# A change to a kernel

A Trainium2 kernel in Tile. Each change is traced through the code before it is run; then its result is given, and at the end why.

## The inputs

From the reference program:

~~~python
D_MODEL = 1024
BATCH = 1
SEQ = 512
DEPTH = 1
CHUNK = 64
LEFT_CHUNKS = 8
BAND = LEFT_CHUNKS + 1
EPS = 1e-5
D_FF = 2816
SSD_HEADS = 16
SSD_HEAD_DIM = 64
SSD_INNER = SSD_HEADS * SSD_HEAD_DIM
SSD_GROUPS = 2
SSD_STATE = 128
CONV_WIDTH = 4
CONV_DIM = SSD_INNER + 2 * SSD_GROUPS * SSD_STATE
ATT_HEADS = 8
ATT_HEAD_DIM = 64
ATT_INNER = ATT_HEADS * ATT_HEAD_DIM
MAX_REL = 256
MIX_WIDTH = SSD_INNER + ATT_INNER
PROJ_DIM = SSD_INNER + CONV_DIM + SSD_HEADS + 3 * ATT_INNER
kernel_name = "hybrid_ssd_chunkattn_macaron_block"
_drawn_inputs = setup_inputs
def setup_inputs(seed: int = 0) -> dict:
    key = jax.random.key(seed)
    ks = jax.random.split(key, 24)
    def nrm(k, shape, scale):
        return jax.random.normal(k, shape, jnp.float32) * scale
    def gain(k, n):
        return 1.0 + nrm(k, (DEPTH, n), 0.02)
    u = jax.random.uniform(ks[10], (DEPTH, SSD_HEADS), jnp.float32)
    dt0 = jnp.exp(u * (np.log(0.1) - np.log(0.001)) + np.log(0.001))
    dt_bias = dt0 + jnp.log(-jnp.expm1(-dt0))
    a_log = jnp.log(jax.random.uniform(ks[11], (DEPTH, SSD_HEADS), jnp.float32, 1.0, 16.0))
    return {
        "x": nrm(ks[0], (BATCH, SEQ, D_MODEL), 1.0),
        "ffn1_norm": gain(ks[1], D_MODEL),
        "ffn1_w_gate": nrm(ks[2], (DEPTH, D_MODEL, D_FF), D_MODEL ** -0.5),
        "ffn1_w_up": nrm(ks[3], (DEPTH, D_MODEL, D_FF), D_MODEL ** -0.5),
        "ffn1_w_down": nrm(ks[4], (DEPTH, D_FF, D_MODEL), D_FF ** -0.5),
        "mix_norm": gain(ks[5], D_MODEL),
        "w_in": nrm(ks[6], (DEPTH, D_MODEL, PROJ_DIM), D_MODEL ** -0.5),
        "conv_w": nrm(ks[7], (DEPTH, CONV_WIDTH, CONV_DIM), CONV_WIDTH ** -0.5),
        "conv_b": nrm(ks[8], (DEPTH, CONV_DIM), 0.02),
        "dt_bias": dt_bias,
        "a_log": a_log,
        "d_skip": 1.0 + nrm(ks[12], (DEPTH, SSD_HEADS), 0.1),
        "ssd_norm": gain(ks[13], SSD_INNER),
        "rel_bias": nrm(ks[14], (DEPTH, ATT_HEADS, 2 * MAX_REL + 1), 0.1),
        "w_out": nrm(ks[15], (DEPTH, MIX_WIDTH, D_MODEL), MIX_WIDTH ** -0.5),
        "ffn2_norm": gain(ks[16], D_MODEL),
        "ffn2_w_gate": nrm(ks[17], (DEPTH, D_MODEL, D_FF), D_MODEL ** -0.5),
        "ffn2_w_up": nrm(ks[18], (DEPTH, D_MODEL, D_FF), D_MODEL ** -0.5),
        "ffn2_w_down": nrm(ks[19], (DEPTH, D_FF, D_MODEL), D_FF ** -0.5),
        "final_norm": 1.0 + nrm(ks[20], (D_MODEL,), 0.02),
    }
def setup_inputs(seed=0):
    import zlib
    import numpy as np
    out = dict(_drawn_inputs(seed))
    spreads = {}
    factors = {'ffn1_norm': 5.128,
     'mix_norm': 2.827,
     'conv_b': 13.781,
     'ssd_norm': 25.174,
     'rel_bias': 24.893,
     'ffn2_norm': 22.628,
     'final_norm': 25.744,
     'd_skip': 36.316}
    for name, (base, spread) in spreads.items():
        noise = np.random.default_rng([zlib.crc32(name.encode()), seed]).standard_normal(out[name].shape)
        drawn = base * np.exp(spread * noise) if base else spread * noise
        out[name] = __import__('jax').numpy.asarray(drawn.astype(out[name].dtype))
    for name, factor in factors.items():
        out[name] = (out[name] * factor).astype(out[name].dtype)
    return out
~~~

## The kernel

This version passes the check below. Parts that the changes do not touch are left out, as marked.

~~~python
from contextlib import ExitStack
import concourse.bass as bass
import concourse.tile as tile
from concourse import mybir
from concourse._compat import with_exitstack
from concourse.masks import make_identity
F32 = mybir.dt.float32
F32R = mybir.dt.float32r
I32 = mybir.dt.int32
AF = mybir.ActivationFunctionType
ALU = mybir.AluOpType
P = 128
SEQ = 512
D = 1024
KD = D // P
DFF = 2816
NF = DFF // P
EPS = 1e-5
NH = 16
HD = 64
AH = 8
NC = SEQ // P
NEG = -3.0e38
# ... lines 24 to 26 left out
NL = 3
C_F1, C_MIX, C_F2, C_FIN, C_SSD = 0, 8, 16, 24, 32
C_CW, C_CB, C_DS, C_DTB, C_AL = 40, 88, 100, 108, 124
NPAR = 140
@with_exitstack
def hybrid_block(ctx: ExitStack, tc, xT, par, wgu1, wd1, win, wdt, wv, wo, rbt, wgu2, wd2, out):
    nc = tc.nc
    V, S, G, T = nc.vector, nc.scalar, nc.gpsimd, nc.tensor
    pool = ctx.enter_context(tc.tile_pool(name="sb", bufs=1))
    psp = ctx.enter_context(tc.tile_pool(name="ps", bufs=1, space=bass.MemoryType.PSUM))
    uid = [0]
    def sb(tag, shape, dt=F32, bufs=1):
        uid[0] += 1
        return pool.tile(shape, dt, tag=tag, name=f"{tag}_{uid[0]}", bufs=bufs)
    def mmps():
        uid[0] += 1
        return psp.tile([P, SEQ], F32, tag="mm", name=f"mm_{uid[0]}", bufs=3)
    def aux():
        uid[0] += 1
        return psp.tile([P, SEQ], F32, tag="aux", name=f"aux_{uid[0]}", bufs=5)
    def f(ap):
        return ap.bitcast(F32)
# ... lines 49 to 62 left out
    cst = sb("s48", [P, 3, P], F32R)
    gt, onl = cst[:, 0], cst[:, 1:3]
    G.affine_select(out=tri, in_=ones, pattern=[[1, P]], base=0, channel_multiplier=-1,
                    compare_op=ALU.is_ge, fill=0.0)
    gtf = sb("fa", [P, P], bufs=3)
    G.affine_select(out=gtf, in_=ones, pattern=[[-1, P]], base=-1, channel_multiplier=1,
                    compare_op=ALU.is_ge, fill=0.0)
# ... lines 70 to 74 left out
    S.copy(out=onl, in_=onf)
    def load(dram, n, c):
        raw = sb("raw", [P, n, c], bufs=4)
        nc.sync.dma_start(out=raw, in_=dram)
        return raw
    def wsplit(src):
        hi = sb("whi", list(src.shape), F32R, bufs=4)
        S.copy(out=hi, in_=src)
        lo = sb("wlo", list(src.shape), F32R, bufs=4)
        V.tensor_tensor(out=lo, in0=src, in1=f(hi), op=ALU.subtract)
        return hi, lo
    class Job:
        def __init__(self, split, *moves):
            self.split, self.moves, self.parts = split, list(moves), None
        def move(self, ahead, force=False):
            while self.moves and (force or ahead <= self.moves[0][0]):
                lead, after, fn = self.moves[0]
                if after and after.parts is None:
                    assert not force
                    return
                fn()
                self.moves.pop(0)
    class Stream:
        def __init__(self):
            self.jobs, self.done, self.used, self.look = [], 0, 0, 3
        def add(self, dram, n, c):
            sub = SEQ // c
            raw = []
            jobs = []
            for a in range(0, n, sub):
                moves = [(5, None, lambda: raw.append(load(dram, n, c)))] if a == 0 else []
                jobs.append(Job(lambda a=a: wsplit(raw[0][:, a:min(n, a + sub)]), *moves))
            self.jobs += jobs
        def get(self):
            i = self.used
            self.used += 1
            while self.done < min(len(self.jobs), i + 1 + self.look):
                job = self.jobs[self.done]
                job.move(0, True)
                job.parts = job.split()
                self.done += 1
            for n in range(self.done, min(len(self.jobs), i + 12)):
                self.jobs[n].move(n - i)
            return self.jobs[i].parts
    ws = Stream()
    def mm3(ps, sh, sl, mh, ml, start, stop, skip=False):
        T.matmul(ps, lhsT=sh, rhs=mh, start=start, stop=False, skip_group_check=skip)
        T.matmul(ps, lhsT=sh, rhs=ml, start=False, stop=False, skip_group_check=skip)
        T.matmul(ps, lhsT=sl, rhs=mh, start=False, stop=stop, skip_group_check=skip)
    def split_act(src, wcol, hi, lo):
        S.activation(out=hi, in_=src, func=AF.Copy, scale=wcol)
        V.scalar_tensor_tensor(out=lo, in0=src, scalar=wcol, in1=f(hi), op0=ALU.mult, op1=ALU.subtract)
    def add_squares(acc, src, first, eng=None):
        if first:
            S.activation(out=acc, in_=src, func=AF.Square)
        else:
            sq = sb("fh", [P, SEQ], bufs=2)
            S.activation(out=sq, in_=src, func=AF.Square)
            (eng or V).tensor_tensor(out=acc, in0=acc, in1=sq, op=ALU.add)
    def rsqrt_tiny(v, n):
        t = sb("rq_t", [P, n], I32)
        V.tensor_scalar(out=t, in0=v.bitcast(I32), scalar1=1, scalar2=None, op0=ALU.logical_shift_right)
        y = sb("rq_y", [P, n], I32)
        V.tensor_scalar(out=y, in0=t, scalar1=-1.0, scalar2=float(0x5F3759DF), op0=ALU.mult, op1=ALU.add)
        yf = y.bitcast(F32)
        for i in range(3):
            q = sb("rq_q", [P, n])
            V.tensor_tensor(out=q, in0=yf, in1=yf, op=ALU.mult)
            r = sb("rq_r", [P, n])
            V.scalar_tensor_tensor(out=r, in0=q, scalar=-0.5, in1=v, op0=ALU.mult, op1=ALU.mult)
            y2 = sb(f"rq_o{i % 2}", [P, n])
            V.scalar_tensor_tensor(out=y2, in0=r, scalar=1.5, in1=yf, op0=ALU.add, op1=ALU.mult)
            yf = y2
        return yf
    def rstd_rows(ps, m, n):
        v = sb("rq_v", [P, m])
        V.tensor_scalar(out=v, in0=ps[:, 0:m], scalar1=1.0 / n, scalar2=EPS, op0=ALU.mult, op1=ALU.add)
        return rsqrt_tiny(v, m)
    def rstd_begin(acc, n):
        ps = aux()
        for t in range(NC):
            T.matmul(ps[:, t:t + 1], lhsT=acc[:, t * P:(t + 1) * P], rhs=ones[:, 0:1], start=True, stop=True)
        r = rstd_rows(ps, NC, n)
        return diag_parts(r, NC, sb("s51", [P, NC, P], F32R), sb("acc", [P, NC, P], F32R)), r
    def diag_parts(r, n, dh, dl):
        W3 = [P, n, P]
        rh = sb("rq_h", [P, n], F32R)
        V.tensor_copy(out=rh, in_=r)
        rl = sb("rq_t", [P, n])
        V.tensor_tensor(out=rl, in0=r, in1=f(rh), op=ALU.subtract)
        for d, c in ((dh, f(rh)), (dl, rl)):
            V.tensor_tensor(out=d, in0=ident.unsqueeze(1).broadcast_to(W3), in1=c.unsqueeze(2).broadcast_to(W3),
                            op=ALU.mult)
        return dh, dl
    def spread(ps, dg):
        for n, d in enumerate(dg):
            T.matmul(ps, lhsT=onesr, rhs=d.rearrange("p a b -> p (a b)"), start=(n == 0), stop=(n == 1))
    def rstd_end(dg):
        pb = aux()
        spread(pb, dg)
        rs = sb("rstd", [P, SEQ], bufs=2)
        S.copy(out=rs, in_=pb)
        return rs
    def xw_pair(k):
        t = sb(f"xw{k}", [P, 2, SEQ], F32R)
        return t[:, 0], t[:, 1]
    def xw_tiles():
        p = [xw_pair(k) for k in range(KD)]
        return [hi for hi, _ in p], [lo for _, lo in p]
    wide = {}
    GROUPS = {22: 8, 36: 4, 40: 4, 44: 4, 52: 4}
    def group(i):
        for g, n in GROUPS.items():
            if g <= i < g + n:
                return g
        return None
    def wide_tile(g, dt=F32R):
        if g not in wide or wide[g][0] != dt:
            wide[g] = dt, sb(f"s{g}", [P, GROUPS[g], SEQ], dt)
        return wide[g][1]
    def slot(i, shape=None, dt=F32R):
        g = group(i)
        if g is not None:
            t = wide_tile(g, dt)[:, i - g]
            if shape:
                t = t[:, 0:shape[1] * shape[2]].rearrange("p (a b) -> p a b", a=shape[1])
            return t
        return sb(f"s{i}", shape or [P, SEQ], dt)
    def xw_slot(k):
        return lambda: xw_pair(k)
    HS = SEQ // 2
    LO, HI = slice(0, HS), slice(HS, SEQ)
    ND = NF // 2
    HSLOT = (22, 26, 36, 44)
    BLOCKS = ((0, 4), (4, 8), (8, 11))
    turn = [0]
    def usplit(src):
        i = turn[0] % 4
        turn[0] += 1
        hi = sb(f"xw{2 * i}", list(src.shape), F32R)
        S.copy(out=hi, in_=src)
        lo = sb(f"xw{2 * i + 1}", list(src.shape), F32R)
        V.tensor_tensor(out=lo, in0=src, in1=f(hi), op=ALU.subtract)
        return hi, lo
    def program(n_last):
        out = [("P", p, d) for p, d in (("A11", 0), ("A21", 0), ("A12", 0), ("P5", 1), ("P1", 1), ("A22", 0), ("P6", 1),
                                        ("P2", 1), ("P7", 1))]
        for d in range(2, ND):
            out += [("P", p, e) for p, e in (("P5", d), ("P1", d), ("P3", d - 1), ("P4", d - 1), ("P6", d), ("P2", d),
                                             ("P7", d))]
            for n in range(2):
                if d == BLOCKS[n][1]:
                    out += [("D", n, o, c) for o in range(KD) for c in range(2)]
        out += [("D", 2, 0, 0), ("P", "P3", ND - 1), ("P", "P4", ND - 1), ("D", 2, 1, 0), ("D", 2, 0, 1), ("D", 2, 1, 1)]
        return out + [("D", 2, o, c) for o in range(2, KD - n_last) for c in range(2)]
    def ffn_weights(wgu, wd, n_last=0):
        bufs, jobs = {}, {}
        def view(d):
            if d not in bufs:
                t = wide_tile((40, 52)[d // 2 % 2], F32)[:, 2 * (d % 2):2 * (d % 2) + 2]
                bufs[d] = t.rearrange("p a (k c) -> p a k c", c=P)
            return bufs[d]
        def plain(key, src):
            def go():
                bufs[key] = sb("raw", [P, 2, 4, P], bufs=4)
                nc.sync.dma_start(out=bufs[key], in_=src)
            return go
        def first(d):
            return lambda: nc.sync.dma_start(out=view(d), in_=wgu[d, 2])
        def more(get, src):
            return lambda: G.dma_start(out=get(), in_=src, accum_op=ALU.add)
        for step in program(n_last):
            if step[0] == "P":
                p, d = step[1:]
                sum_ = lambda d=d: view(d)
                A = wgu[d]
                if p[0] == "A":
                    n = ("A11", "A12", "A21", "A22").index(p)
                    j = Job(lambda p=p: usplit(bufs[p]), (5, None, plain(p, A[n])))
                elif p == "P1":
                    j = Job(lambda d=d: usplit(bufs["g", d]), (5, None, plain(("g", d), A[0])))
                elif p == "P2":
                    j = Job(lambda d=d: usplit(bufs["g2", d]), (4, None, plain(("g2", d), A[1])))
                elif p == "P4":
                    j = Job(lambda d=d: usplit(bufs["u2", d]), (4, None, plain(("u2", d), A[3])))
                elif p == "P5":
                    j = Job(lambda d=d: usplit(view(d)), (10, jobs.get(("P3", d - 4)), first(d)),
                            (7, None, more(sum_, A[3])))
                elif p == "P6":
                    j = Job(lambda d=d: usplit(view(d)), (6, jobs["P5", d], more(sum_, A[0])))
                elif p == "P7":
                    j = Job(lambda d=d: usplit(bufs["g", d]), (6, jobs["P1", d], more(lambda d=d: bufs["g", d], A[2])))
                else:
                    j = Job(lambda d=d: usplit(view(d)), (6, jobs["P6", d], more(sum_, A[1])))
                jobs[p, d] = j
                ws.jobs.append(j)
            else:
                n, o, c = step[1:]
                if c == 0:
                    a, b = 2 * BLOCKS[n][0], 2 * BLOCKS[n][1]
                    at = len(ws.jobs)
                    ws.add(wd[o, :, a:b, :], b - a, P)
                    late = ws.jobs.pop() if (n, o) in ((2, 0), (2, 1)) else None
                    if late:
                        jobs["late", o] = late
                elif ("late", o) in jobs and n == 2:
                    ws.jobs.append(jobs["late", o])
    class XCombos:
        def __init__(self, wcol):
            self.wcol = wcol
            it = iter(list(range(4, 22)) + list(range(30, 36)))
            two = lambda: (slot(next(it)), slot(next(it)))
            self.b1, self.b2, self.t23 = [[two() for _ in range(4)] for _ in range(3)]
            self.xw = wide_tile(22, F32)
        def half(self, t, j):
            return [p[:, (j % 2) * HS:(j % 2 + 1) * HS] for p in t[j // 2]]
        def col(self, k):
            return pt[:, self.wcol + k:self.wcol + k + 1]
        def base(self, src, k):
            split_act(src, self.col(k), *(self.b1 + self.b2)[k])
        def weigh(self, src, k):
            if k < 4:
                S.activation(out=self.xw[:, k], in_=src, func=AF.Copy, scale=self.col(k))
            else:
                V.tensor_scalar(out=self.xw[:, k], in0=src, scalar1=self.col(k), scalar2=None, op0=ALU.mult)
        def sum1(self):
            x1 = self.xw[:, 0:4]
            V.tensor_tensor(out=x1[:, :, LO], in0=x1[:, :, LO], in1=x1[:, :, HI], op=ALU.subtract)
        def sums23(self):
            x1, x2 = self.xw[:, 0:4], self.xw[:, 4:8]
            V.tensor_tensor(out=x1[:, :, HI], in0=x2[:, :, HI], in1=x1[:, :, HI], op=ALU.subtract)
            V.scalar_tensor_tensor(out=x2[:, :, HI], in0=x2[:, :, HI], scalar=-1.0, in1=x1[:, :, LO], op0=ALU.mult,
                                   op1=ALU.subtract)
        def sum4(self):
            x2 = self.xw[:, 4:8]
            V.scalar_tensor_tensor(out=x2[:, :, LO], in0=x2[:, :, HI], scalar=-1.0, in1=x2[:, :, LO], op0=ALU.mult,
                                   op1=ALU.subtract)
        def split(self, d, src):
            S.copy(out=d[0], in_=src)
            V.tensor_tensor(out=d[1], in0=src, in1=f(d[0]), op=ALU.subtract)
        def parts1(self):
            for k in range(4):
                self.split([p[:, HI] for p in self.b1[k]], self.xw[:, k, LO])
        def two(self, dst):
            return [p.rearrange("p (a b) -> p a b", a=2) for p in dst]
        def parts23(self, k):
            self.split(self.two(self.t23[k]), self.xw[:, k::4, HI])
        def parts4(self):
            self.t4 = [(slot(2 * i), slot(2 * i + 1)) for i in range(2)]
            for i in range(2):
                self.split(self.two(self.t4[i]), self.xw[:, 4 + 2 * i:6 + 2 * i, LO])
        def moving(self, p, k):
            if p == "P4":
                return self.half(self.t4, k)
            if p[0] == "A":
                return (self.b1, self.b2)[p in ("A12", "A22")][k]
            t, h = {"P1": (self.b1, LO), "P5": (self.b1, HI), "P2": (self.b2, LO), "P3": (self.b2, HI),
                    "P6": (self.t23, HI), "P7": (self.t23, LO)}[p]
            return [a[:, h] for a in t[k]]
    def ffn(xc, early, after, last=None, n_last=0):
        st = {}
        hh, hl = {}, {}
        rs = []
        early = early(rs)
        def h_tiles(d):
            q = HSLOT[d % 4]
            th, tl = [wide_tile(group(q))[:, i - group(q):i - group(q) + 2] for i in (q, q + 2)]
            for j in range(2):
                hh[2 * d + j], hl[2 * d + j] = th[:, j], tl[:, j]
            return th, tl
        def plain(p):
            if not st:
                st["A1"], st["A2"] = [mmps(), mmps()], [aux(), aux()]
            wh, wl = ws.get()
            for k in range(4):
                for j in range(2):
                    mm3(st["A" + p[1]][j], wh[:, j, k], wl[:, j, k], *xc.moving(p, k), p[2] == "1" and k == 0,
                        p[2] == "2" and k == 3)
        def plain_end():
            th, tl = h_tiles(0)
            for j in range(2):
                a = sb("fa", [P, SEQ], bufs=3)
                V.tensor_tensor(out=a, in0=st["A1"][j], in1=rs[0], op=ALU.mult)
                s = sb("fs", [P, SEQ], bufs=2)
                S.activation(out=s, in_=a, func=AF.Silu)
                V.tensor_tensor(out=s, in0=s, in1=rs[1], op=ALU.mult)
                h = sb("fh", [P, SEQ], bufs=2)
                V.scalar_tensor_tensor(out=h, in0=st["A2"][j], scalar=-1.0, in1=s, op0=ALU.mult, op1=ALU.mult)
                S.copy(out=th[:, j], in_=h)
                V.tensor_tensor(out=tl[:, j], in0=h, in1=f(th[:, j]), op=ALU.subtract)
            del st["A1"], st["A2"]
        def run(p, d):
            if d not in st:
                st[d] = dict(X=mmps(), L=aux(), H=aux(), c=slot(49 + 2 * (d % 2), None, F32))
            e = st[d]
            wh, wl = ws.get()
            ps = e[{"P2": "L", "P5": "H", "P3": "H"}.get(p, "X")]
            for j in range(2):
                for k in range(4):
                    mh, ml = xc.moving(p, k)
                    for n, (sw, m) in enumerate(((wh, mh), (wh, ml), (wl, mh))):
                        T.matmul(ps[:, j * HS:(j + 1) * HS], lhsT=sw[:, j, k], rhs=m,
                                 start=(p in ("P1", "P2", "P5") and j == 0 and k == 0 and n == 0),
                                 stop=(k == 3 and n == 2), skip_group_check=True)
            if p == "P1":
                e["a"] = sb("fa", [P, SEQ], bufs=3)
                S.copy(out=e["a"], in_=ps)
            elif p == "P6":
                e["b"] = sb("fu", [P, SEQ], bufs=2)
                S.copy(out=e["b"], in_=ps)
            elif p == "P7":
                S.copy(out=e["c"], in_=ps)
                V.tensor_tensor(out=e["a"], in0=e["L"], in1=e["a"], op=ALU.add)
                V.tensor_tensor(out=e["c"], in0=e["H"], in1=e["c"], op=ALU.add)
            elif p == "P3":
                V.tensor_tensor(out=e["b"], in0=e["H"], in1=e["b"], op=ALU.add)
                e["s"] = []
                for t, h in (("a", LO), ("b", HI)):
                    g = e[t].rearrange("p (j a) -> p j a", j=2)
                    V.tensor_tensor(out=g, in0=g, in1=rs[0][:, h].unsqueeze(1).broadcast_to([P, 2, HS]), op=ALU.mult)
                    s = sb("fs", [P, SEQ], bufs=2)
                    S.activation(out=s, in_=e[t], func=AF.Silu)
                    s3 = s.rearrange("p (j a) -> p j a", j=2)
                    V.tensor_tensor(out=s3, in0=s3, in1=rs[1][:, h].unsqueeze(1).broadcast_to([P, 2, HS]), op=ALU.mult)
                    e["s"].append(s)
            elif p == "P4":
                th, tl = h_tiles(d)
                for u, s, h in ((ps, e["s"][0], LO), (e["c"], e["s"][1], HI)):
                    t = sb("fh", [P, SEQ], bufs=2)
                    V.tensor_tensor(out=t, in0=u, in1=s, op=ALU.mult)
                    t3 = t.rearrange("p (j a) -> p j a", j=2)
                    S.copy(out=th[:, :, h], in_=t3)
                    V.tensor_tensor(out=tl[:, :, h], in0=t3, in1=f(th[:, :, h]), op=ALU.subtract)
                del st[d]
        def add(o, ps):
            V.tensor_tensor(out=x[:, o], in0=x[:, o], in1=ps, op=ALU.add)
        pss = {}
        for i, step in enumerate(program(n_last)):
            if step[0] == "P":
                if step[1][0] == "A":
                    plain(step[1])
                else:
                    run(*step[1:])
                if next(early, None):
                    plain_end()
                continue
            n, o, c = step[1:]
            if c == 0:
                pss[o] = mmps()
            a, b = 2 * BLOCKS[n][0], 2 * BLOCKS[n][1]
            wh, wl = ws.get()
            for k in range(a + 4 * c, min(a + 4 * c + 4, b)):
                mm3(pss[o], wh[:, (k - a) % 4], wl[:, (k - a) % 4], hh[k], hl[k], k == a, k == b - 1)
            if c == 1:
                add(o, pss[o])
                if n == 2:
                    after(o)
        if last:
            a, b = 2 * BLOCKS[2][0], 2 * BLOCKS[2][1]
            last([hh[k] for k in range(a, b)], [hl[k] for k in range(a, b)])
    x2, accs = [], []
    def after1(o):
        if o == 0:
            x2.extend(xw_tiles())
            accs.append(sb("acc", [P, SEQ]))
        split_act(x[:, o], pt[:, C_MIX + o:C_MIX + o + 1], x2[0][o], x2[1][o])
        add_squares(accs[0], x[:, o], o == 0)
    ffn_weights(wgu1, wd1)
    raw0 = sb("raw", [P, 2, 4, P], bufs=4)
    for n in range(2):
        nc.sync.dma_start(out=x[:, 2 * n], in_=xT[:, 2 * n])
        nc.sync.dma_start(out=raw0[:, :, 2 * n:2 * n + 2], in_=wgu1[0, 0, :, :, 2 * n:2 * n + 2])
        nc.sync.dma_start(out=x[:, 2 * n + 1], in_=xT[:, 2 * n + 1])
    ws.jobs[1].move(0, True)
    nc.sync.dma_start(out=x[:, 4:6], in_=xT[:, 4:6])
    ws.jobs[2].move(0, True)
    nc.sync.dma_start(out=x[:, 6:8], in_=xT[:, 6:8])
    S.dma_start(out=dtw, in_=wdt)
    dwb = sb("s50", [P, 2, KD, 32], F32R)
    dw, dw0 = dwb[:, 0], dwb[:, 1]
    G.memset(f(dw0), 0.0)
    xc1 = XCombos(C_F1)
    def first_unit():
        turn[0] = 1
        hi, lo = [sb(f"xw{i}", [P, 2, 4, P], F32R) for i in range(2)]
        for n in range(2):
            xc1.base(x[:, 2 * n], 2 * n)
            k = slice(2 * n, 2 * n + 2)
            S.copy(out=hi[:, :, k], in_=raw0[:, :, k])
            V.tensor_tensor(out=lo[:, :, k], in0=raw0[:, :, k], in1=f(hi[:, :, k]), op=ALU.subtract)
            xc1.base(x[:, 2 * n + 1], 2 * n + 1)
        return hi, lo
    ws.jobs[0] = Job(first_unit)
    def rstd_both(rs, dg):
        pb = aux()
        spread(pb, dg)
        for scale in (1.0, -0.5):
            r = sb("rstd", [P, SEQ], bufs=2)
            S.activation(out=r, in_=pb, func=AF.Copy, scale=scale)
            rs.append(r)
    def early(xc, rs, acc, squares):
        for k in range(KD):
            xc.weigh(x[:, k], k)
        xc.sum1()
        ws.look = max(ws.look, 2)
        yield
        xc.parts1()
        squares(range(0, 4))
        ws.look = 3
        yield
        xc.sums23()
        for k in range(4):
            xc.parts23(k)
        squares(range(4, KD))
        yield
        dg, _ = rstd_begin(acc, D)
        yield
        xc.sum4()
        yield
        rstd_both(rs, dg)
        yield True
        xc.parts4()
        yield
    def early1(rs):
        for k in range(4, 8):
            xc1.base(x[:, k], k)
        yield
        acc = sb("acc", [P, SEQ])
        yield from early(xc1, rs, acc, lambda ks: [add_squares(acc, x[:, k], k == 0, G) for k in ks])
        S.copy(out=dw[:, :, 0:16], in_=dtw)
        S.copy(out=dw0[:, :, 0:16], in_=dtw)
        V.tensor_tensor(out=dw[:, :, 16:32], in0=dtw, in1=f(dw[:, :, 0:16]), op=ALU.subtract)
        yield
    ws.look = 1
    ffn(xc1, early1, after1)
    xh, xl = x2
    ZT, XT, BT, CT, QT, KT = 0, 8, 16, 18, 20, 24
    order = []
    for g in range(2):
        order += [BT + g, CT + g] + [XT + 4 * g + i for i in range(4)]
    for t in FILL1 + FILL2:
        order += ['v'] if t == 'v' else [ZT + int(t[1])] if t[0] == 'z' else [QT + int(t[1]), KT + int(t[1])]
    for t in order:
        if t == 'v':
            for i in range(4):
                ws.add(wv[:, 2 * i:2 * i + 2, :], 2, SEQ)
        else:
            ws.add(win[t], KD, P)
    for o in range(KD):
        ws.add(wo[o, :, 0:8, :], 8, P)
    for o in range(0, KD, 2):
        ws.add(wo[o:o + 2, :, 8:12, :].rearrange("o p k c -> p o k c"), 2, 4 * P)
    def proj_gen(ah, al, done):
        ps = mmps()
        for k in range(KD):
            if k % 4 == 0:
                wh, wl = ws.get()
            mm3(ps, wh[:, k % 4], wl[:, k % 4], ah[k], al[k], k == 0, k == KD - 1)
            if k % 2 == 1 and k < KD - 1:
                yield
        done(ps)
        yield
    def conv(ci, dst, ps):
        u = sb("fa", [P, SEQ], bufs=3)
        V.tensor_tensor(out=u, in0=ps, in1=rs, op=ALU.mult)
        y = sb("fs", [P, SEQ], bufs=2)
        def cw(j):
            return pt[:, C_CW + 12 * j + ci:C_CW + 12 * j + ci + 1]
# ... lines 543 to 549 left out
    def bc(g):
        tiles = [slot(8 + 4 * g + i, None, F32) for i in range(2)]
        gens = [proj_gen(xh, xl, lambda ps, i=i: conv(8 + 2 * i + g, tiles[i], ps)) for i in range(2)]
        for i in (0, 0, 0, 1, 1, 1, 0, 1):
            next(gens[i], None)
            yield
        bf.append(tiles[0])
        cf.append(tiles[1])
# ... lines 558 to 561 left out
        th = slot(10 + 4 * g, [P, NC - 1, P], F32)
# ... lines 563 to 569 left out
        V.tensor_tensor(out=t, in0=pa.rearrange("p (c l) -> p c l", c=NC),
                        in1=tri.unsqueeze(1).broadcast_to([P, NC, P]), op=ALU.mult)
        cbm.append(t)
    Y = [slot(i, None, F32) for i in range(8)]
    def gate(i, ps):
        a = sb("fa", [P, SEQ], bufs=3)
        V.tensor_tensor(out=a, in0=ps, in1=rs, op=ALU.mult)
        z = sb("fs", [P, SEQ], bufs=2)
        S.activation(out=z, in_=a, func=AF.Silu)
        V.tensor_tensor(out=Y[i], in0=Y[i], in1=z, op=ALU.mult)
        add_squares(acc3, Y[i], i == 0)
# ... lines 581 to 599 left out
        V.tensor_tensor(out=xd.rearrange("p (h d) -> p h d", h=8), in0=pa.rearrange("p (h d) -> p h d", h=8),
                        in1=dt[:, c, heads].unsqueeze(2).broadcast_to([P, 8, HD]), op=ALU.mult)
# ... lines 602 to 605 left out
    def ssd_mask(st):
# ... lines 607 to 609 left out
        for q in range(2):
# ... lines 611 to 614 left out
            E = slot(40 + q, None, F32)
# ... lines 616 to 650 left out
        py = aux()
# ... lines 652 to 697 left out
        V.scalar_tensor_tensor(out=a, in0=ps, scalar=(-(HD ** -0.5), 1.0)[n], in1=rs, op0=ALU.mult, op1=ALU.mult)
# ... lines 699 to 716 left out
    def qk_gen(j):
        for n in range(2):
            yield from proj_gen(xh, xl, lambda ps: do_qk(j, n, ps))
    def fill_by(names):
        for t in names:
            if t == 'v':
                yield from do_v()
            elif t[0] == 'z':
                yield from proj_gen(xh, xl, lambda ps: gate(int(t[1]), ps))
            else:
                yield from qk_gen(int(t[1]))
    def fill1():
        yield from bc(1)
        for i in range(4, 8):
            yield from proj_gen(xh, xl, lambda ps: conv(i, Y[i], ps))
        yield from fill_by(FILL1)
    class Filler:
        def __init__(self, gen, total, slots):
            self.gen, self.rate, self.due = gen, total / slots, 0.0
        def __call__(self):
            self.due += self.rate
            while self.due >= 0.5:
                self.due -= 1.0
                next(self.gen, None)
# ... lines 741 to 745 left out
    for _ in range(3):
        next(bc0)
    dg, r = rstd_begin(accs[0], D)
    rcol = sb("rcol", [P, NC])
    V.tensor_copy(out=rcol, in_=r)
    for _ in range(3):
        next(bc0)
    rs = rstd_end(dg)
    acc3 = sb("acc", [P, SEQ])
    dtr = slot(44, None, F32)
    V.tensor_tensor(out=dtr[0:32], in0=ps[0:32], in1=rs[0:32], op=ALU.mult)
# ... lines 757 to 763 left out
    V.tensor_tensor(out=v0, in0=pa4[:, :, 0:16], in1=pt[:, C_DTB:C_DTB + 16].unsqueeze(1).broadcast_to(W4), op=ALU.add)
    vv = dtt[:, 1]
    V.tensor_tensor(out=vv, in0=v0, in1=pa4[:, :, 16:32], op=ALU.add)
    ab = dtt[:, 2]
    V.scalar_tensor_tensor(out=ab, in0=vv, scalar=-1.0, in1=vv, op0=ALU.mult, op1=ALU.max)
# ... lines 769 to 771 left out
    V.tensor_scalar(out=d2, in0=e, scalar1=2.0, scalar2=None, op0=ALU.add)
    r2 = dtt[:, 5]
    V.reciprocal(out=r2, in_=d2)
    zr = dtt[:, 6]
    V.tensor_tensor(out=zr, in0=e, in1=r2, op=ALU.mult)
    z2 = dtt[:, 7]
    V.tensor_tensor(out=z2, in0=zr, in1=zr, op=ALU.mult)
    hs = sb("dt8", W4)
    V.tensor_scalar(out=hs, in0=z2, scalar1=2.0 / 17.0, scalar2=None, op0=ALU.mult)
    for n in (15, 13, 11, 9, 7, 5, 3):
        V.scalar_tensor_tensor(out=hs, in0=hs, scalar=2.0 / n, in1=z2, op0=ALU.add, op1=ALU.mult)
    lp = dtt[:, 2]
    V.scalar_tensor_tensor(out=lp, in0=hs, scalar=2.0, in1=zr, op0=ALU.add, op1=ALU.mult)
    dt = sb("dt9", W4)
    V.scalar_tensor_tensor(out=dt, in0=vv, scalar=0.0, in1=lp, op0=ALU.max, op1=ALU.add)
# ... lines 787 to 789 left out
    V.scalar_tensor_tensor(out=dtA, in0=dt, scalar=-1.0, in1=ea.unsqueeze(1).broadcast_to(W4), op0=ALU.mult, op1=ALU.mult)
    dah = sb("dt11", W4, F32R)
    V.tensor_copy(out=dah, in_=dtA)
    dal = sb("dt12", W4, F32R)
    V.tensor_tensor(out=dal, in0=dtA, in1=f(dah), op=ALU.subtract)
    cd = sb("dt13", W4)
    dout = sb("dt14", W4)
    for _ in bc0:
        pass
    for i in range(4):
        for _ in proj_gen(xh, xl, lambda ps: conv(i, Y[i], ps)):
# ... lines 801 to 829 left out
    for _ in fill.gen:
        pass
    ath, atl = [], []
    def bias_tile(hd):
        traw = sb("fu", [P, SEQ], bufs=2)
        S.dma_start(out=traw, in_=rbt[hd])
        tb = sb("fh", [P, SEQ], bufs=2)
        G.tensor_scalar(out=tb, in0=traw, scalar1=-1.0, scalar2=None, op0=ALU.mult)
        G.memset(tb[0:HD, SEQ - HD:SEQ], -NEG)
        return tb
# ... lines 840 to 850 left out
        V.tensor_tensor_reduce(out=sc[:, 0:w], in0=psx[:, 0:w], in1=st["tb"][:, SEQ - w:SEQ], scale=1.0,
                               scalar=3.0e38, op0=ALU.add, op1=ALU.min, accum_out=mn)
# ... lines 853 to 856 left out
        V.reciprocal(out=ri, in_=sm)
        V.tensor_scalar(out=pr[:, 0:w], in0=pr[:, 0:w], scalar1=ri, scalar2=None, op0=ALU.mult)
# ... lines 859 to 865 left out
        for n, (t, src) in enumerate(((wide_tile(36), None), (wide_tile(40), wide_tile(36)))):
# ... lines 867 to 887 left out
        V.tensor_tensor(out=t[rows], in0=po[rows], in1=t[rows], op=ALU.add)
        S.copy(out=ath[j][rows], in_=t[rows])
        V.tensor_tensor(out=atl[j][rows], in0=t[rows], in1=f(ath[j][rows]), op=ALU.subtract)
    def fill2():
        dg, _ = rstd_begin(acc3, D)
        gh, gl = [], []
        total = 8 * len(FILL2)
        for n, _ in enumerate(fill_by(FILL2)):
# ... lines 896 to 902 left out
            yield
        def done(o, ps):
            t = sb("fa", [P, SEQ], bufs=3)
            V.tensor_tensor(out=t, in0=ps, in1=rs3, op=ALU.mult)
            V.tensor_tensor(out=x[:, o], in0=x[:, o], in1=t, op=ALU.add)
        for o in range(KD):
            yield from proj_gen(gh, gl, lambda ps: done(o, ps))
    steps = [dict(hd=hd, i=i) for hd in range(AH) for i in (3, 2, 1, 0)]
    fill = Filler(fill2(), RATE2, 2 * len(steps))
    LAG, VLAG = 2, 1
    for n in range(len(steps) + LAG + VLAG):
        if n < len(steps):
            st = steps[n]
            st["tb"] = bias_tile(st["hd"]) if st["i"] == 3 else steps[n - 1]["tb"]
            att_scores(st)
        m = n - LAG - VLAG
        if m >= 0 and steps[m]["i"] == 0:
            att_values(steps[m]["hd"])
        m = n - LAG
        if 0 <= m < len(steps):
            att_transpose(steps[m])
            fill()
        fill()
    for _ in fill.gen:
        pass
    ffn_weights(wgu2, wd2, NL)
    xc3 = XCombos(C_F2)
    accs.append(sb("acc", [P, SEQ]))
    for o in range(KD):
        wh, wl = ws.get()
        ps = mmps()
        for k in range(4):
            a = slice(k * P, (k + 1) * P)
            mm3(ps, wh[:, 0, a], wl[:, 0, a], ath[k], atl[k], k == 0, k == 3)
        V.tensor_tensor(out=x[:, o], in0=x[:, o], in1=ps, op=ALU.add)
        xc3.base(x[:, o], o)
        add_squares(accs[1], x[:, o], o == 0, G)
    def early2(rs):
        yield
        yield from early(xc3, rs, accs[1], lambda ks: None)
    def after2(o):
        if o == 0:
            accs.append(sb("acc", [P, SEQ]))
        add_squares(accs[2], x[:, o], o == 0)
        S.activation(out=x[:, o], in_=x[:, o], func=AF.Copy, scale=pt[:, C_FIN + o:C_FIN + o + 1])
        if o == 0:
            S.activation(out=sb("rq_o0", [P, 1]), in_=ones[:, 0:1], func=AF.Sqrt)
    def last2(hh, hl):
        n_k = len(hh)
        a = 2 * BLOCKS[2][0]
        wt = []
        for n, o in enumerate(range(KD - NL, KD)):
            raw = load(wd2[o, :, a:a + n_k, :], n_k, P)
            hi, lo = [sb(f"xw{i}", [P, n_k, P], F32R) for i in (2 * n, 2 * n + 1)]
            S.copy(out=hi, in_=raw)
            V.tensor_tensor(out=lo, in0=raw, in1=f(hi), op=ALU.subtract)
            wt.append((hi, lo))
        H = SEQ // 2
        sq = sb("fh", [P, SEQ], bufs=2)
        for half in range(2):
            ts_ = slice(half * H, half * H + H)
            for n, o in enumerate(range(KD - NL, KD)):
                ps = mmps()
                hi, lo = wt[n]
# ... lines 967 to 990 left out
            V.scalar_tensor_tensor(out=r, in0=q, scalar=-0.5, in1=v, op0=ALU.mult, op1=ALU.mult)
            rs = sb("rq_o0", [P, 2])
            V.scalar_tensor_tensor(out=rs, in0=r, scalar=1.5, in1=y, op0=ALU.add, op1=ALU.mult)
            dg = sb("fa", [P, 2, P], bufs=3)
            V.tensor_tensor(out=dg, in0=ident.unsqueeze(1).broadcast_to([P, 2, P]),
                            in1=rs.unsqueeze(2).broadcast_to([P, 2, P]), op=ALU.mult)
            pb = aux()
            T.matmul(pb[:, 0:H], lhsT=ones, rhs=dg.rearrange("p a b -> p (a b)"), start=True, stop=True)
            for k0, k1 in ((0, 3), (3, 6), (6, 8)):
                V.tensor_tensor(out=x[:, k0:k1, ts_], in0=x[:, k0:k1, ts_],
                                in1=pb[:, 0:H].unsqueeze(1).broadcast_to([P, k1 - k0, H]), op=ALU.mult)
                (nc.sync if k0 != 3 else S).dma_start(out=out[:, k0:k1, ts_], in_=x[:, k0:k1, ts_])
    ffn(xc3, early2, after2, last=last2, n_last=NL)
def _layout(i):
    import numpy as np
    g = {k: np.asarray(v) for k, v in i.items()}
    a = {}
    def tiles(w):
        K, M = w.shape
        return np.ascontiguousarray(w.reshape(K // P, P, M // P, P).transpose(2, 1, 0, 3))
    def cols(v):
        return v.reshape(-1, P).T
    a["xT"] = np.ascontiguousarray(g["x"][0].T.reshape(KD, P, SEQ).transpose(1, 0, 2))
    rep = lambda v: np.broadcast_to(v[None, :], (P, v.shape[0]))
    a["par"] = np.ascontiguousarray(np.concatenate(
        [cols(g["ffn1_norm"][0]), cols(g["mix_norm"][0]), cols(g["ffn2_norm"][0]), cols(g["final_norm"]),
         cols(g["ssd_norm"][0])] + [cols(g["conv_w"][0, j]) for j in range(4)] +
        [cols(g["conv_b"][0]), cols(np.repeat(g["d_skip"][0], HD)), rep(g["dt_bias"][0]), rep(g["a_log"][0])], axis=1))
    for n in (1, 2):
        a[f"wgu{n}"] = np.ascontiguousarray(np.concatenate(
            [tiles(g[f"ffn{n}_w_{w}"][0]).reshape(NF // 2, 2, P, 2, 4, P).transpose(0, 3, 2, 1, 4, 5)
             for w in ("gate", "up")], axis=1))
        a[f"wd{n}"] = tiles(g[f"ffn{n}_w_down"][0])
    w = g["w_in"][0]
    a["win"] = tiles(np.concatenate([w[:, 0:2560], w[:, 2576:3600]], axis=1))
    a["wdt"] = np.ascontiguousarray(w[:, 2560:2576].reshape(KD, P, 16).transpose(1, 0, 2))
    a["wv"] = np.ascontiguousarray(w[:, 3600:4112].reshape(KD, P, SEQ).transpose(1, 0, 2))
    a["wo"] = tiles(g["w_out"][0])
    rel = np.clip(np.arange(P)[:, None] + 384 - np.arange(SEQ)[None, :], -256, 256) + 256
    a["rbt"] = np.ascontiguousarray(g["rel_bias"][0][:, rel])
    return a
_ORDER = ["xT", "par", "wgu1", "wd1", "win", "wdt", "wv", "wo", "rbt", "wgu2", "wd2"]
def kernel(**inputs):
# ... lines 1034 to 1040 left out
    args = [nc.dram_tensor(n, arrays[n].shape, _mybir.dt.from_np(arrays[n].dtype), kind="ExternalInput").ap()
            for n in _ORDER]
    args.append(nc.dram_tensor("outT", (P, KD, SEQ), F32, kind="ExternalOutput").ap())
# ... lines 1044 to 1049 left out
~~~

## The check

Each version is built for the chip and then run in the instruction-level simulator with its race detector on. The run must end, and the outputs must be finite and agree with the reference within bounds. A version can fail by a data race, a semaphore race, a deadlock, NaN or inf, wrong values, a read of memory that it has not written, or a refusal by the build. The simulator fills memory that was never written with NaN and refuses most reads of bytes that still belong to an earlier tile. Tile gives a tile its slot at its first write; tiles of one tag take their slots in the order in which the code first writes them, while other ready work may be reordered; a deadlock over slots is found when the kernel is built. The race detector takes semaphore waits and drains, with what follows from them, as order. Queue order serves between TensorE's matmuls and transposes, except in the row-tile case below; on another engine it does not order a compute instruction's write after an earlier compute instruction's read, whatever the distance. It also counts as data races, when nothing orders them, two engines on one PSUM bank and 32-partition quadrant, reads included; two matmuls from different row tiles of one tiling mode into one bank and quadrant; and two Pool instructions in which different Q7 cores both read or both write the same 16 partitions, the cores being counted from each operand's start partition. A wait on an engine's compute instruction covers its earlier compute instructions. Most reads of SBUF or PSUM bytes last written under another tensor's name are refused, padding included.

## Change 1, to the kernel above

~~~diff
--- before.py
+++ after.py
@@ -85,10 +85,14 @@
         return hi, lo
     class Job:
         def __init__(self, split, *moves):
-            self.split, self.moves, self.parts = split, list(moves), None
+            self.split, self.moves, self.parts, self.holds = split, list(moves), None, self
         def move(self, ahead, force=False):
             while self.moves and (force or ahead <= self.moves[0][0]):
                 lead, after, fn = self.moves[0]
+                if after == "raw":
+                    after = ws.raws[-4] if len(ws.raws) > 3 else None
+                    if not after or after.parts is not None:
+                        ws.raws.append(self.holds)
                 if after and after.parts is None:
                     assert not force
                     return
@@ -96,14 +100,15 @@
                 self.moves.pop(0)
     class Stream:
         def __init__(self):
-            self.jobs, self.done, self.used, self.look = [], 0, 0, 3
+            self.jobs, self.done, self.used, self.look, self.raws = [], 0, 0, 3, []
         def add(self, dram, n, c):
             sub = SEQ // c
             raw = []
             jobs = []
             for a in range(0, n, sub):
-                moves = [(5, None, lambda: raw.append(load(dram, n, c)))] if a == 0 else []
+                moves = [(5, "raw", lambda: raw.append(load(dram, n, c)))] if a == 0 else []
                 jobs.append(Job(lambda a=a: wsplit(raw[0][:, a:min(n, a + sub)]), *moves))
+            jobs[0].holds = jobs[-1]
             self.jobs += jobs
         def get(self):
             i = self.used
@@ -124,13 +129,13 @@
     def split_act(src, wcol, hi, lo):
         S.activation(out=hi, in_=src, func=AF.Copy, scale=wcol)
         V.scalar_tensor_tensor(out=lo, in0=src, scalar=wcol, in1=f(hi), op0=ALU.mult, op1=ALU.subtract)
-    def add_squares(acc, src, first, eng=None):
+    def add_squares(acc, src, first):
         if first:
             S.activation(out=acc, in_=src, func=AF.Square)
         else:
             sq = sb("fh", [P, SEQ], bufs=2)
             S.activation(out=sq, in_=src, func=AF.Square)
-            (eng or V).tensor_tensor(out=acc, in0=acc, in1=sq, op=ALU.add)
+            V.tensor_tensor(out=acc, in0=acc, in1=sq, op=ALU.add)
     def rsqrt_tiny(v, n):
         t = sb("rq_t", [P, n], I32)
         V.tensor_scalar(out=t, in0=v.bitcast(I32), scalar1=1, scalar2=None, op0=ALU.logical_shift_right)
@@ -216,10 +221,14 @@
         lo = sb(f"xw{2 * i + 1}", list(src.shape), F32R)
         V.tensor_tensor(out=lo, in0=src, in1=f(hi), op=ALU.subtract)
         return hi, lo
-    def program(n_last):
-        out = [("P", p, d) for p, d in (("A11", 0), ("A21", 0), ("A12", 0), ("P5", 1), ("P1", 1), ("A22", 0), ("P6", 1),
-                                        ("P2", 1), ("P7", 1))]
-        for d in range(2, ND):
+    def program(plain, n_last):
+        if plain == 1:
+            out = [("A11", 0), ("A21", 0), ("A12", 0), ("P1", 1), ("P5", 1), ("A22", 0), ("P6", 1), ("P2", 1), ("P7", 1)]
+        else:
+            out = [(a, d) for d in range(plain) for a in ("A11", "A21", "A12", "A22")]
+            out += [(p, plain) for p in ("P5", "P1", "P6", "P2", "P7")]
+        out = [("P", p, d) for p, d in out]
+        for d in range(plain + 1, ND):
             out += [("P", p, e) for p, e in (("P5", d), ("P1", d), ("P3", d - 1), ("P4", d - 1), ("P6", d), ("P2", d),
                                              ("P7", d))]
             for n in range(2):
@@ -227,14 +236,14 @@
                     out += [("D", n, o, c) for o in range(KD) for c in range(2)]
         out += [("D", 2, 0, 0), ("P", "P3", ND - 1), ("P", "P4", ND - 1), ("D", 2, 1, 0), ("D", 2, 0, 1), ("D", 2, 1, 1)]
         return out + [("D", 2, o, c) for o in range(2, KD - n_last) for c in range(2)]
-    def ffn_weights(wgu, wd, n_last=0):
+    def ffn_weights(wgu, wd, plain, n_last=0):
         bufs, jobs = {}, {}
         def view(d):
             if d not in bufs:
                 t = wide_tile((40, 52)[d // 2 % 2], F32)[:, 2 * (d % 2):2 * (d % 2) + 2]
                 bufs[d] = t.rearrange("p a (k c) -> p a k c", c=P)
             return bufs[d]
-        def plain(key, src):
+        def whole(key, src):
             def go():
                 bufs[key] = sb("raw", [P, 2, 4, P], bufs=4)
                 nc.sync.dma_start(out=bufs[key], in_=src)
@@ -243,22 +252,22 @@
             return lambda: nc.sync.dma_start(out=view(d), in_=wgu[d, 2])
         def more(get, src):
             return lambda: G.dma_start(out=get(), in_=src, accum_op=ALU.add)
-        for step in program(n_last):
+        for step in program(plain, n_last):
             if step[0] == "P":
                 p, d = step[1:]
                 sum_ = lambda d=d: view(d)
                 A = wgu[d]
                 if p[0] == "A":
                     n = ("A11", "A12", "A21", "A22").index(p)
-                    j = Job(lambda p=p: usplit(bufs[p]), (5, None, plain(p, A[n])))
+                    j = Job(lambda k=(p, d): usplit(bufs[k]), (6, "raw", whole((p, d), A[n])))
                 elif p == "P1":
-                    j = Job(lambda d=d: usplit(bufs["g", d]), (5, None, plain(("g", d), A[0])))
+                    j = Job(lambda d=d: usplit(bufs["g", d]), (6, "raw", whole(("g", d), A[0])))
                 elif p == "P2":
-                    j = Job(lambda d=d: usplit(bufs["g2", d]), (4, None, plain(("g2", d), A[1])))
+                    j = Job(lambda d=d: usplit(bufs["g2", d]), (5, "raw", whole(("g2", d), A[1])))
                 elif p == "P4":
-                    j = Job(lambda d=d: usplit(bufs["u2", d]), (4, None, plain(("u2", d), A[3])))
+                    j = Job(lambda d=d: usplit(bufs["u2", d]), (5, "raw", whole(("u2", d), A[3])))
                 elif p == "P5":
-                    j = Job(lambda d=d: usplit(view(d)), (10, jobs.get(("P3", d - 4)), first(d)),
+                    j = Job(lambda d=d: usplit(view(d)), (9, jobs.get(("P3", d - 4)), first(d)),
                             (7, None, more(sum_, A[3])))
                 elif p == "P6":
                     j = Job(lambda d=d: usplit(view(d)), (6, jobs["P5", d], more(sum_, A[0])))
@@ -267,6 +276,8 @@
                 else:
                     j = Job(lambda d=d: usplit(view(d)), (6, jobs["P6", d], more(sum_, A[1])))
                 jobs[p, d] = j
+                if p == "P7":
+                    jobs["P1", d].holds = j
                 ws.jobs.append(j)
             else:
                 n, o, c = step[1:]
@@ -331,7 +342,7 @@
             t, h = {"P1": (self.b1, LO), "P5": (self.b1, HI), "P2": (self.b2, LO), "P3": (self.b2, HI),
                     "P6": (self.t23, HI), "P7": (self.t23, LO)}[p]
             return [a[:, h] for a in t[k]]
-    def ffn(xc, early, after, last=None, n_last=0):
+    def ffn(xc, n_plain, early, after, last=None, n_last=0):
         st = {}
         hh, hl = {}, {}
         rs = []
@@ -342,27 +353,29 @@
             for j in range(2):
                 hh[2 * d + j], hl[2 * d + j] = th[:, j], tl[:, j]
             return th, tl
-        def plain(p):
-            if not st:
-                st["A1"], st["A2"] = [mmps(), mmps()], [aux(), aux()]
+        def plain(p, d):
+            if p == "A11":
+                st["A1", d] = [mmps(), aux() if d else mmps()]
+            elif p == "A21":
+                st["A2", d] = [mmps(), mmps()] if d else [aux(), aux()]
             wh, wl = ws.get()
             for k in range(4):
                 for j in range(2):
-                    mm3(st["A" + p[1]][j], wh[:, j, k], wl[:, j, k], *xc.moving(p, k), p[2] == "1" and k == 0,
+                    mm3(st["A" + p[1], d][j], wh[:, j, k], wl[:, j, k], *xc.moving(p, k), p[2] == "1" and k == 0,
                         p[2] == "2" and k == 3)
-        def plain_end():
-            th, tl = h_tiles(0)
+        def plain_end(d):
+            th, tl = h_tiles(d)
             for j in range(2):
                 a = sb("fa", [P, SEQ], bufs=3)
-                V.tensor_tensor(out=a, in0=st["A1"][j], in1=rs[0], op=ALU.mult)
+                V.tensor_tensor(out=a, in0=st["A1", d][j], in1=rs[0], op=ALU.mult)
                 s = sb("fs", [P, SEQ], bufs=2)
                 S.activation(out=s, in_=a, func=AF.Silu)
                 V.tensor_tensor(out=s, in0=s, in1=rs[1], op=ALU.mult)
                 h = sb("fh", [P, SEQ], bufs=2)
-                V.scalar_tensor_tensor(out=h, in0=st["A2"][j], scalar=-1.0, in1=s, op0=ALU.mult, op1=ALU.mult)
+                V.scalar_tensor_tensor(out=h, in0=st["A2", d][j], scalar=-1.0, in1=s, op0=ALU.mult, op1=ALU.mult)
                 S.copy(out=th[:, j], in_=h)
                 V.tensor_tensor(out=tl[:, j], in0=h, in1=f(th[:, j]), op=ALU.subtract)
-            del st["A1"], st["A2"]
+            del st["A1", d], st["A2", d]
         def run(p, d):
             if d not in st:
                 st[d] = dict(X=mmps(), L=aux(), H=aux(), c=slot(49 + 2 * (d % 2), None, F32))
@@ -409,14 +422,15 @@
         def add(o, ps):
             V.tensor_tensor(out=x[:, o], in0=x[:, o], in1=ps, op=ALU.add)
         pss = {}
-        for i, step in enumerate(program(n_last)):
+        for i, step in enumerate(program(n_plain, n_last)):
             if step[0] == "P":
                 if step[1][0] == "A":
-                    plain(step[1])
+                    plain(*step[1:])
                 else:
                     run(*step[1:])
-                if next(early, None):
-                    plain_end()
+                done = next(early, None)
+                if done is not None:
+                    plain_end(done)
                 continue
             n, o, c = step[1:]
             if c == 0:
@@ -439,8 +453,9 @@
             accs.append(sb("acc", [P, SEQ]))
         split_act(x[:, o], pt[:, C_MIX + o:C_MIX + o + 1], x2[0][o], x2[1][o])
         add_squares(accs[0], x[:, o], o == 0)
-    ffn_weights(wgu1, wd1)
+    ffn_weights(wgu1, wd1, 2)
     raw0 = sb("raw", [P, 2, 4, P], bufs=4)
+    ws.raws.append(ws.jobs[0])
     for n in range(2):
         nc.sync.dma_start(out=x[:, 2 * n], in_=xT[:, 2 * n])
         nc.sync.dma_start(out=raw0[:, :, 2 * n:2 * n + 2], in_=wgu1[0, 0, :, :, 2 * n:2 * n + 2])
@@ -464,7 +479,7 @@
             V.tensor_tensor(out=lo[:, :, k], in0=raw0[:, :, k], in1=f(hi[:, :, k]), op=ALU.subtract)
             xc1.base(x[:, 2 * n + 1], 2 * n + 1)
         return hi, lo
-    ws.jobs[0] = Job(first_unit)
+    ws.jobs[0].split, ws.jobs[0].moves = first_unit, []
     def rstd_both(rs, dg):
         pb = aux()
         spread(pb, dg)
@@ -472,41 +487,41 @@
             r = sb("rstd", [P, SEQ], bufs=2)
             S.activation(out=r, in_=pb, func=AF.Copy, scale=scale)
             rs.append(r)
-    def early(xc, rs, acc, squares):
-        for k in range(KD):
-            xc.weigh(x[:, k], k)
-        xc.sum1()
-        ws.look = max(ws.look, 2)
-        yield
-        xc.parts1()
-        squares(range(0, 4))
-        ws.look = 3
-        yield
-        xc.sums23()
-        for k in range(4):
-            xc.parts23(k)
-        squares(range(4, KD))
-        yield
-        dg, _ = rstd_begin(acc, D)
-        yield
-        xc.sum4()
-        yield
-        rstd_both(rs, dg)
-        yield True
-        xc.parts4()
-        yield
     def early1(rs):
         for k in range(4, 8):
             xc1.base(x[:, k], k)
         yield
         acc = sb("acc", [P, SEQ])
-        yield from early(xc1, rs, acc, lambda ks: [add_squares(acc, x[:, k], k == 0, G) for k in ks])
+        for k in range(KD):
+            add_squares(acc, x[:, k], k == 0)
+        ws.look = 2
+        yield
+        dg, _ = rstd_begin(acc, D)
+        ws.look = 3
+        yield
+        rstd_both(rs, dg)
+        yield 0
+        for k in range(KD):
+            xc1.weigh(x[:, k], k)
+        yield
+        xc1.sum1()
+        xc1.parts1()
+        yield
+        xc1.sums23()
+        yield
+        yield 1
+        for k in range(4):
+            xc1.parts23(k)
+        xc1.sum4()
+        yield
+        xc1.parts4()
+        yield
         S.copy(out=dw[:, :, 0:16], in_=dtw)
         S.copy(out=dw0[:, :, 0:16], in_=dtw)
         V.tensor_tensor(out=dw[:, :, 16:32], in0=dtw, in1=f(dw[:, :, 0:16]), op=ALU.subtract)
         yield
     ws.look = 1
-    ffn(xc1, early1, after1)
+    ffn(xc1, 2, early1, after1)
     xh, xl = x2
     ZT, XT, BT, CT, QT, KT = 0, 8, 16, 18, 20, 24
     order = []
@@ -925,7 +940,7 @@
         fill()
     for _ in fill.gen:
         pass
-    ffn_weights(wgu2, wd2, NL)
+    ffn_weights(wgu2, wd2, 1, NL)
     xc3 = XCombos(C_F2)
     accs.append(sb("acc", [P, SEQ]))
     for o in range(KD):
@@ -936,10 +951,26 @@
             mm3(ps, wh[:, 0, a], wl[:, 0, a], ath[k], atl[k], k == 0, k == 3)
         V.tensor_tensor(out=x[:, o], in0=x[:, o], in1=ps, op=ALU.add)
         xc3.base(x[:, o], o)
-        add_squares(accs[1], x[:, o], o == 0, G)
+        add_squares(accs[1], x[:, o], o == 0)
     def early2(rs):
-        yield
-        yield from early(xc3, rs, accs[1], lambda ks: None)
+        for k in range(KD):
+            xc3.weigh(x[:, k], k)
+        yield
+        xc3.sum1()
+        dg, _ = rstd_begin(accs[1], D)
+        yield
+        xc3.parts1()
+        rstd_both(rs, dg)
+        yield
+        xc3.sums23()
+        yield
+        for k in range(4):
+            xc3.parts23(k)
+        yield
+        xc3.sum4()
+        yield 0
+        xc3.parts4()
+        yield
     def after2(o):
         if o == 0:
             accs.append(sb("acc", [P, SEQ]))
@@ -1000,7 +1031,7 @@
                 V.tensor_tensor(out=x[:, k0:k1, ts_], in0=x[:, k0:k1, ts_],
                                 in1=pb[:, 0:H].unsqueeze(1).broadcast_to([P, k1 - k0, H]), op=ALU.mult)
                 (nc.sync if k0 != 3 else S).dma_start(out=out[:, k0:k1, ts_], in_=x[:, k0:k1, ts_])
-    ffn(xc3, early2, after2, last=last2, n_last=NL)
+    ffn(xc3, 1, early2, after2, last=last2, n_last=NL)
 def _layout(i):
     import numpy as np
     g = {k: np.asarray(v) for k, v in i.items()}
~~~

### Trace

1. The hunks in order.
- `Job` gains `holds`; `move` gains the `"raw"` rule over `ws.raws`, the four buffers of tag `raw`.
- `Stream.add` uses `"raw"` and points `jobs[0].holds` at the last job.
- `add_squares` loses `eng`; the adds into `acc` go to Vector.
- `program(plain, n_last)` emits two plain d units for the first FFN and one for the second.
- `ffn_weights`: `plain` becomes `whole`, keys become `(p, d)`, leads change to 6, 5 and 9, and P1 holds until P7.
- `ffn`, `plain`, `plain_end`: per-d PSUM tiles; for d=1, A1 is `[mmps(), aux()]` and A2 is `[mmps(), mmps()]`. `plain_end(d)` runs on a yielded number.
- `raws` is seeded with `ws.jobs[0]`, whose split and moves are replaced in place.
- The shared `early` goes; `early1` now yields 0 before `weigh`. `early2` is written out.
- Calls: `ffn(xc1, 2, ...)` and `ffn(xc3, 1, ...)`.

2. Can the `"raw"` rule trip `assert not force`? The first FFN's list is 0 A11, 1 A21, 2 A12, 3 A22, 4 to 7 the same for d=1, 8 P5, 9 P1, 10 P6, 11 P2, 12 P7, 13 P5, 14 P1, 15 P3, 16 P4, 17 P6, 18 P2. Forced moves of jobs 1 and 2 find one and two entries, so `after` is None and raws becomes [0, 1, 2]. First `get()`, look 1: jobs 0 and 1 get parts; job 3 finds three entries and loads; job 4 tests job 0 (done), job 5 tests job 1 (done), and job 6 tests job 2 (not done) and returns unforced without appending. Middle: P4 at 16 tests job 7; P2 at 18 tests P1 of 9, whose `holds` is P7 at 12, done by then. Steady order is P1, P4, P2 per d, so the entry four back is always an earlier job. At the tail, D(2,0) holds its late job, which stands before D(2,3) in the list. The assertion is not reached here.

3. Do the weight halves keep distinct names? `bufs[(p, d)]` separates A11 of d=0 from A11 of d=1, and `lambda k=(p, d)` binds at creation. Job 0 does not call `whole`; `first_unit` reads `raw0`. Closed by `ws.jobs[0].split, ws.jobs[0].moves = first_unit, []`.

4. PSUM for two plain units. d=0 holds mm 0 and 1 and two aux. `rstd_begin` and `rstd_both` take aux 3 and 4. d=1 takes mm 2 and one aux (the fifth), then two mm, which wait for d=0's `A1` reads. Those reads are the first Vector operation of each `plain_end(0)` pass and need only `rs[0]`. Both groups fit the 3 + 5 banks and each tile owns its bank, so `start` of one group does not clear another's bits.

5. `early1` against the steps of `ffn`. i=0 A11: bases 4 to 7. i=1 A21: squares into `acc`. i=2 A12: `rstd_begin`. i=3 A22: `rstd_both`, `yield 0`, so `plain_end(0)`. i=4 A11 of d=1: `weigh` for k 0 to 7. i=5: `sum1`, `parts1`. i=6: `sums23`. i=7 A22 of d=1: `yield 1`, so `plain_end(1)`. i=8 P5: `parts23`, `sum4`. i=9 P1: `parts4`. P5 of d=2 runs at i=8.

6. `parts1` writes `b1[k][:, HI]` at i=5 from the subtracted x. Plain A11 and A21 of d=1 at i=4 and i=5 read whole `b1`. The call for step 5 comes after `plain` in the loop, so A21 of d=1 is emitted before `parts1` overwrites; the write waits for those reads. A12 and A22 of d=1 read `b2`, which nothing rewrites. P5 at i=8 reads `b1` HI, P6 at i=10 reads `t23`, written at i=8, and P4 of d=2 comes after i=9. The values are those intended.

7. Which tiles share tag `s22`? `XCombos.__init__` runs `self.xw = wide_tile(22, F32)`, leaving `wide[22] = (F32, t)`. `h_tiles(0)` has q = 22 and calls `wide_tile(group(q))` with F32R. The dtype differs, so `sb("s22", [P, 8, SEQ], F32R)` makes a second tile, bufs=1. `h_tiles(1)` has q = 26, group 22, and takes rows 4 to 7 of this second tile. `self.xw` still names the first one.

8. Which of the two is written first? The constructor writes nothing to `xw`. Its first write is `S.activation(out=self.xw[:, k], ...)` in `weigh`, at i=4. The F32R tile's first write is `S.copy(out=th[:, j], in_=h)` in `plain_end(0)`, at i=3. A slot is given at the first write, in the code's order within a tag, so the F32R h tile gets the only `s22` slot and `xw` must wait for its release. Before the change `weigh` ran at i=1 and `plain_end` at i=6, so `xw` had the slot first, and the h write only had to wait for `parts4`, which depended on nothing in h.

9. When is the h tile released? After its last reader. `hh[0..3]` and `hl[0..3]` are read by `D` block 0, inserted at `d == 4`, for all eight o with c=0. Could those reads finish without `xw`? Each `pss[o]` is an `mmps()` of three buffers, freed by `add(o, pss[o])` after c=1, which multiplies `hh[4..7]`, the outputs of d=2 and d=3. So o=3 cannot start until `hh[4..7]` exist. Those come from `run`, whose P5 reads `b1` HI from `parts1`, P6 and P7 read `t23`, and P4 reads `t4`, all derived from `xw`.

10. The circle: `weigh` waits for the `s22` slot; the slot waits for D block 0; D block 0 waits for h of d=2 and 3; that waits for `parts1`, `parts23` and `parts4`; those wait for `weigh`. Reordering ready work cannot break it, since every link is a data or slot dependency. Could the h copy be held back behind `weigh`? The order of first writes in a tag is the code's order, so no.

11. Second FFN: `early2` runs `weigh` at i=0 and yields 0 at i=5; `xc3.xw` is first written before `h_tiles(0)`, and `parts4` follows without needing h. No circle there. `add_squares` on Vector over SBUF tiles is legal. The left-out parts of conv, att_* and ssd_* are not touched and are not used here.

12. Weighing: the raw ledger, PSUM and combination values close. The order of first writes in tag `s22` does not: it makes a slot cycle on every schedule, met while the kernel is built, before any value is computed. The forecast is a deadlock.

Verdict before the run: it deadlocks (chance of passing: 5 in 100).

### Result

The version deadlocked.

~~~text
DeadlockException: Deadlock detected!
Tile s50_859_5088 (needed by I-5092, InstMemset from kernel.py::727) is waiting for a slot of tag 's50' of pool 'sb' (bufs=1); all of that tag's slots are held by s50_15_110.
Tile s48_919_5378 (needed by I-5381, InstMemset from kernel.py::727) is waiting for a slot of tag 's48' of pool 'sb' (bufs=1); all of that tag's slots are held by s48_9_86.
Tile s52_860_5089 (needed by I-5096, InstMemset from kernel.py::727) is waiting for a slot of tag 's52' of pool 'sb' (bufs=1); all of that tag's slots are held by s52_50_163.
Tile s22_40_136 (needed by I-415, InstActivation from kernel.py::308) is waiting for a slot of tag 's22' of pool 'sb' (bufs=1); all of that tag's slots are held by s22_94_365.
Tile xw0_127_586 (needed by I-587, InstTensorCopy from kernel.py::220) is waiting for a slot of tag 'xw0' of pool 'sb' (bufs=1); all of that tag's slots are held by xw0_107_425.
Tile xw4_137_658 (needed by I-659, InstTensorCopy from kernel.py::220) is waiting for a slot of tag 'xw4' of pool 'sb' (bufs=1); all of that tag's slots are held by xw4_112_497.
Tile xw6_141_691 (needed by I-692, InstTensorCopy from kernel.py::220) is waiting for a slot of tag 'xw6' of pool 'sb' (bufs=1); all of that tag's slots are held by xw6_124_547.
Tile raw_155_792 (needed by I-793, InstDMACopy from kernel.py::249) is waiting for a slot of tag 'raw' of pool 'sb' (bufs=4); all of that tag's slots are held by raw_126_551, raw_139_662, raw_149_730, raw_90_332.
Tile xw2_150_758 (needed by I-759, InstTensorCopy from kernel.py::220) is waiting for a slot of tag 'xw2' of pool 'sb' (bufs=1); all of that tag's slots are held by xw2_134_625.
If the tiles on a line above must be live at the same time, raise bufs= for their tag or give some of them another tag.
  line 1075, in kernel: with _tile.TileContext(nc) as tc:
~~~

## Trying a fix

Steps 8 to 10 found this: s22_40_136 is `self.xw`, wanted by I-415 in `weigh`, and s22_94_365 is the h tile. The repair must keep h of both plain units out of group 22; rotating `HSLOT` does so without moving any step of `early1`.

~~~diff
--- before.py
+++ after.py
@@ -211,5 +211,5 @@
     LO, HI = slice(0, HS), slice(HS, SEQ)
     ND = NF // 2
-    HSLOT = (22, 26, 36, 44)
+    HSLOT = (36, 44, 22, 26)
     BLOCKS = ((0, 4), (4, 8), (8, 11))
     turn = [0]
~~~

Units 0 and 1 now write groups 36 and 44. Group 22 first takes h at P4 of d=2, after `parts4` in the code, so `xw` gets its slot first and its readers need no h. Four quarters still rotate, with no added space. The new order also reaches the second FFN, where groups 36 and 44 follow attention tiles, and the left-out lines there are the main risk, together with any fault that the deadlock hid. Chance of passing: 84 in 100.

The patched version passed the check.

The run confirms the one-line patch through build and simulator, not on a chip. It cures the fault and keeps the whole change. The ledger, PSUM and `add_squares` hunks passed only together. "The repair must keep h of both plain units out" is false: `weigh` before `yield 0`, or unit 0 alone elsewhere, also breaks this circle. That attention tiles used group 44 guessed at left-out lines.

## Why change 1 failed

The rule comes from the stated check: a tile takes its slot at its first write, and tiles of one tag are first written in code order. In a tag with one slot, a tile that is written first must therefore be releasable without anything computed from the tile that waits behind it.

Before the change `weigh` ran at i=1 and `plain_end` at i=6, so the h write waited only for readers of `xw`, which need no h.

On a chip. The build stops while the instructions are being ordered, so no program exists and nothing reaches a chip.

The trace in hindsight. Steps 7 to 10 decided it. Step 9 is false where it ends the h tile's life at block 0 ("read by `D` block 0"): `wide[22]` keeps the F32R tile, so `h_tiles(4)`, `(5)`, `(8)` and `(9)` write the same one. Its readers run at least to block 2, which reads `hh[16]` to `hh[19]`. Step 10 repeats this in "the slot waits for D block 0". The circle stands, since block 0 is among the readers.

Recounting steps 2, 4, 5 and 11 gives their numbers again: raws [0, 1, 2], eight PSUM banks, `weigh` at i=4, and `yield 0` at i=5 of the second FFN. The pass of the patched version settles the doubts about the raw ledger and PSUM for the build and simulator.

To carry over. When a change moves a generator's steps so that another tile is written earlier, list the first writes of each bufs=1 tag in code order, and ask whether the tile now first can be released without the one now second. Two dtypes requested from one cached group make two tiles of one tag.
